# A change to a kernel

A Trainium2 kernel in raw Bass. Each change is traced through the code before it is run; then its result is given, and at the end why.

## The inputs

From the reference program:

~~~python
D_MODEL = 1024
BATCH = 1
SEQ = 256
DEPTH = 2
CHUNK = 64
Q_BLOCK = 128
ROPE_THETA = 10000.0
EPS = 1e-6
A_HEADS = 4
A_HEAD_DIM = 64
A_V_DIM = 2 * A_HEAD_DIM
B_HEADS = 8
B_KV_HEADS = 2
B_HEAD_DIM = 64
WINDOW = 128
WINDOW_CHUNKS = WINDOW // CHUNK
A_Q = A_HEADS * 2 * A_HEAD_DIM
A_K = A_HEADS * 2 * A_HEAD_DIM
A_V = A_HEADS * A_V_DIM
B_Q = B_HEADS * B_HEAD_DIM
B_K = B_KV_HEADS * B_HEAD_DIM
B_V = B_KV_HEADS * B_HEAD_DIM
L0_IN = A_Q + A_K + A_V + B_Q + B_K + B_V
L0_OUT = A_V + B_Q
L0_SPLIT = (A_Q, A_Q + A_K, A_Q + A_K + A_V, A_Q + A_K + A_V + B_Q,
            A_Q + A_K + A_V + B_Q + B_K)
C_HEADS = 16
C_Q_RANK = 256
C_KV_RANK = 128
C_NOPE = 64
C_ROPE = 32
C_V = 64
C_QK = C_NOPE + C_ROPE
C_IN = C_Q_RANK + C_KV_RANK + C_ROPE
C_OUT = C_HEADS * C_V
D_FF = 2816
N_EXPERTS = 8
TOP_K = 2
D_FF_EXPERT = 3584
kernel_name = "hybrid_diff_swa_mla_moe_trunk"
_drawn_inputs = setup_inputs
def setup_inputs(seed: int = 0) -> dict:
    key = jax.random.key(seed)
    ks = jax.random.split(key, 32)
    def w(k, shape, fan_in):
        return jax.random.normal(k, shape, jnp.float32) * fan_in ** -0.5
    def gain(k, n):
        return 1.0 + 0.05 * jax.random.normal(k, (n,), jnp.float32)
    return {
        "x": jax.random.normal(ks[0], (BATCH, SEQ, D_MODEL), jnp.float32),
        "l0_norm_attn": gain(ks[1], D_MODEL),
        "l0_w_in": w(ks[2], (D_MODEL, L0_IN), D_MODEL),
        "l0_a_q_norm": gain(ks[3], A_HEAD_DIM),
        "l0_a_k_norm": gain(ks[4], A_HEAD_DIM),
        "l0_a_lambda": 0.1 * jax.random.normal(ks[5], (4, A_HEAD_DIM), jnp.float32),
        "l0_a_subln": gain(ks[6], A_V_DIM),
        "l0_b_q_norm": gain(ks[7], B_HEAD_DIM),
        "l0_b_k_norm": gain(ks[8], B_HEAD_DIM),
        "l0_b_sinks": 0.5 * jax.random.normal(ks[9], (B_HEADS,), jnp.float32),
        "l0_w_out": w(ks[10], (L0_OUT, D_MODEL), L0_OUT),
        "l0_norm_ffn": gain(ks[11], D_MODEL),
        "l0_ffn_w_gu": w(ks[12], (D_MODEL, 2 * D_FF), D_MODEL),
        "l0_ffn_w_down": w(ks[13], (D_FF, D_MODEL), D_FF),
        "l1_norm_attn": gain(ks[14], D_MODEL),
        "l1_c_w_in": w(ks[15], (D_MODEL, C_IN), D_MODEL),
        "l1_c_q_lora_norm": gain(ks[16], C_Q_RANK),
        "l1_c_kv_lora_norm": gain(ks[17], C_KV_RANK),
        "l1_c_w_uq": w(ks[18], (C_Q_RANK, C_HEADS * C_QK), C_Q_RANK),
        "l1_c_w_ukv": w(ks[19], (C_KV_RANK, C_HEADS * (C_NOPE + C_V)), C_KV_RANK),
        "l1_c_q_norm": gain(ks[20], C_QK),
        "l1_c_k_norm": gain(ks[21], C_QK),
        "l1_c_w_out": w(ks[22], (C_OUT, D_MODEL), C_OUT),
        "l1_norm_ffn": gain(ks[23], D_MODEL),
        "l1_router": w(ks[24], (D_MODEL, N_EXPERTS), D_MODEL),
        "l1_exp_w_gu": w(ks[25], (N_EXPERTS, D_MODEL, 2 * D_FF_EXPERT), D_MODEL),
        "l1_exp_w_down": w(ks[26], (N_EXPERTS, D_FF_EXPERT, D_MODEL), D_FF_EXPERT),
    }
def setup_inputs(seed=0):
    import zlib
    import numpy as np
    out = dict(_drawn_inputs(seed))
    spreads = {}
    factors = {'l0_b_q_norm': 4.691,
     'l0_b_k_norm': 4.711,
     'l0_b_sinks': 8.0,
     'l1_c_q_lora_norm': 3.955,
     'l1_c_kv_lora_norm': 3.08,
     'l1_c_q_norm': 8.0,
     'l1_c_k_norm': 4.146}
    for name, (base, spread) in spreads.items():
        noise = np.random.default_rng([zlib.crc32(name.encode()), seed]).standard_normal(out[name].shape)
        drawn = base * np.exp(spread * noise) if base else spread * noise
        out[name] = __import__('jax').numpy.asarray(drawn.astype(out[name].dtype))
    for name, factor in factors.items():
        out[name] = (out[name] * factor).astype(out[name].dtype)
    return out
~~~

## The kernel

This version passes the check below. Parts that the changes do not touch are left out, as marked.

~~~python
import math
import numpy as np
import concourse.bass as bass
from concourse import mybir
from contextlib import ExitStack
P = 128
D = 1024
SEQ = 256
NT = SEQ // P
KC = D // P
CHUNK = 64
EPS = 1e-6
# ... lines 13 to 15 left out
ZB_Q, ZB_K, ZB_V = 1536, 2048, 2176
L0_IN = 2304
N_QK_A, N_QK_B = 16, 10
C_HEADS, C_NOPE, C_ROPE, C_V = 16, 64, 32, 64
C_QK = C_NOPE + C_ROPE
C_QR, C_KVR = 256, 128
C_IN = C_QR + C_KVR + C_ROPE
# ... lines 23 to 26 left out
COLS = 512
RING = 6
SLOTS = 3
PIECE = 2048
# ... lines 31 to 34 left out
        step = min(rows // P, PIECE // w)
# ... lines 36 to 47 left out
OUT1 = dense_pieces("w_out1", D, D)
# ... lines 49 to 53 left out
        step = PIECE // w
        for kind in ("ffn_g", "ffn_u"):
# ... lines 56 to 75 left out
NU = len(EXP)
# ... lines 77 to 84 left out
CAP = NG * GROUP
GROUPS_AT = (3, 2, 3, 3, 2, 3, 3, 2)
# ... lines 87 to 105 left out
SPLIT_BLOCKS = len(BLOCK0) - 2
SCATS = SPLIT_BLOCKS + NT
GATHER_AT = {0: (1, 2), 1: (2, 4), 3: (4, 6), 5: (6, 8)}
GATHERS = {0: (0, 1)} | {i0: (i0, i1) for i0, i1 in GATHER_AT.values()}
# ... lines 110 to 119 left out
    return max(i0 for i0 in GATHERS if i0 <= i)
# ... lines 121 to 129 left out
def scatters_before(p, i):
    if p == 0:
        return 4 * sum(at < i for at in SCATTER_AT) + (4 if i > NE else 0)
# ... lines 133 to 145 stand in the diff
SLAB_HOMES = 15
FREE_HOME = SLAB_HOMES + LATE_HOMES
EARLY_HOME = FREE_HOME + FREE_HOMES
# ... lines 149 to 201 left out
X_LORA = X_NORM2 + 4
X_MERGE1 = X_LORA + 2
# ... lines 204 to 225 left out
R_NORM0, R_QK0, R_SUB, R_NORM1, R_NORM2, R_LORA, R_KQ1, R_NORM3 = 0, 2, 10, 12, 14, 16, 18, 22
R_COLS = [1, 1] + [n for n in IN0_HEADS for _ in range(NT)] + [4, 4, 1, 1, 1, 1, 2, 2, 16, 16, 16, 16, 1, 1]
R_OFF = [sum(R_COLS[:i]) for i in range(len(R_COLS))]
def build(nc, A):
    f32, f32r, i32 = mybir.dt.float32, mybir.dt.float32r, mybir.dt.int32
    ALU, ACT, AX = mybir.AluOpType, mybir.ActivationFunctionType, mybir.AxisListType
    ctx = ExitStack()
    with ctx:
        def sb(name, shape, dt=f32):
            return ctx.enter_context(nc.sbuf_tensor(name, shape, dt))
        def sem(name):
            return ctx.enter_context(nc.semaphore(name))
# ... lines 238 to 246 left out
        homes = placed("homes", [P, 15, PIECE], f32, 0)
        x = sb("x_res", [P, NT, D])
        h = sb("h_tok", [P, NT, D])
# ... lines 250 to 254 left out
        stat = sb("stat", [P, sum(R_COLS)])
# ... lines 256 to 277 left out
        arena2 = arena[:, 6432:14624]
        arena3 = arena[:, 14624:17184]
# ... lines 280 to 294 left out
        k1 = arena1[:, 0:NT * 1536].rearrange("p (t n) -> p t n", t=NT)
# ... lines 296 to 327 left out
        gate = arena3[:, 0:1536].rearrange("p (g n) -> p g n", g=NG)
        last_weights = (triu, ones)
        raw_gains = arena3[:, D:D + 4 * HD].rearrange("p (k d) -> p k d", k=4)
        raw_lam = arena3[:, D + 256:D + 512].rearrange("p (k d) -> p k d", k=4)
# ... lines 332 to 338 stand in the diff
            if kind == "C" and i < 4:
                return PS[:, (0, 1, 6, 7)[i], :].rearrange("p (m s n) -> p m s n", m=2, s=2)
            b = 6 * (i % 2)
# ... lines 342 to 349 stand in the diff
        act = arena3[:, 1024:2048].rearrange("p (b n) -> p b n", b=2)
        hflat = h[:, :, :].rearrange("p t n -> p (t n)")
        rope_tmp = hflat[:, 1536:2048]
        q1 = (hflat[:, 0:1536], arena3[:, 1024:2560])
        tab0 = tabs[:, 0:1024].rearrange("p (k t c d) -> p k t c d", k=4, t=NT, c=2)
        tab1 = [o.rearrange("p (t c) -> p t c", t=NT) for o in (misc[:, 0:128], tabs[:, 0:128])]
        PS = ctx.enter_context(nc.psum_tensor("PS", [P, 8, COLS], f32))
        def bank(b):
            return PS[:, b, :]
# ... lines 359 to 374 left out
        tabs_built = sem("tabs_built")
        pool_step = sem("pool_step")
        dve_step = sem("dve_step")
        act_step = sem("act_step")
        squared = sem("squared")
        ms_ready = sem("ms_ready")
# ... lines 381 to 393 left out
        qk_normed = sem("qk_normed")
        qk_transposed = sem("qk_transposed")
        qkT_ready = sem("qkT_ready")
        scored = sem("scored")
        first_tile = sem("first_tile_done")
        qkT_copied = sem("qkT_copied")
        k_ready = sem("keys_ready")
        v_ready = sem("last_values_ready")
        v_copied = sem("first_values_copied")
# ... lines 403 to 408 stand in the diff
        probs_ready = sem("probs_ready")
        sums_kept = sem("first_map_sums_kept")
        sinks_ready = sem("sinks_ready")
        probs_transposed = sem("probs_transposed")
# ... lines 413 to 453 left out
        def bc(ap, axis, n):
            shape = list(ap.shape)
            return ap.unsqueeze(axis).broadcast_to(shape[:axis] + [n] + shape[axis:])
# ... lines 457 to 572 left out
        def _(pool):
            steps = [0]
            def link(ins):
                steps[0] += 1
                ins.then_inc(pool_step, 1)
                pool.wait_ge(pool_step, steps[0])
# ... lines 579 to 581 left out
            def rsqrt(r):
                pool.wait_ge(ms_ready, r + 1)
                s = stat[:, R_OFF[r]:R_OFF[r] + R_COLS[r]]
                pool.tensor_tensor(s, s, neg_half[:, 0:R_COLS[r]], ALU.pow).then_inc(rstd_ready, 1)
# ... lines 586 to 615 left out
            half = C_ROPE // 2
            for t in range(NT):
                pool.wait_ge(evacuated, 11 + t)
                pool.wait_ge(squared, 17 + t)
                kr, out, tmp = z1[:, t, C_QR + C_KVR:C_IN], k_rope[:, t, 0:32], k_rope[:, t, 32:64]
                cos, sin = tab1[1][:, t, 0:C_ROPE], tab1[1][:, t, C_ROPE:]
                link(pool.tensor_tensor(tmp[:, 0:half], kr[:, half:], sin[:, 0:half], ALU.mult))
                link(pool.tensor_tensor(tmp[:, half:], kr[:, 0:half], sin[:, half:], ALU.mult))
                link(pool.tensor_tensor(out, kr, cos, ALU.mult))
# ... lines 625 to 632 stand in the diff
            rsqrt(R_NORM3)
            rsqrt(R_NORM3 + 1)
        @block.scalar
        def _(a):
            steps = [0]
            def link(ins):
                steps[0] += 1
                ins.then_inc(act_step, 1)
                a.wait_ge(act_step, steps[0])
            def split_part(u, k):
# ... lines 643 to 647 left out
                for o0, o1, g in halves[k]:
                    hi, src = w_hi[:, u % SLOTS, o0:o1], ring[:, ring_slot(u), o0:o1]
# ... lines 650 to 666 left out
            def split_bank(i, dst, src):
                a.wait_ge(transposed, i + 1)
                a.activation(dst, src, ACT.Copy).then_inc(hi_split, 1)
# ... lines 670 to 677 left out
            def norm_square(r, t, out):
                a.activation(out, x[:, t, :], ACT.Square,
                             accum_out=stat[:, R_OFF[r + t]:R_OFF[r + t] + 1]).then_inc(squared, 1)
            def attention(s0, kind, ahead, i0):
                def exps(i):
# ... lines 683 to 693 stand in the diff
                            a.wait_ge(sinks_ready, 2 * t + j - 1)
                            a.activation(sm[:, 16:20], sm[:, 12:16], ACT.Exp)
                        for m in range(2):
# ... lines 697 to 703 stand in the diff
                    nb = (t + 1) * (1 if kind == "AB" and p < 4 else 2)
                    a.wait_ge(probs_transposed, s0 + j + 1)
                    if j >= 2:
                        a.wait_ge(pv_done, s0 + j - 1)
                    a.activation(probsT[:, j % 2, 0:nb, :],
                                 bank(2 + j % 2)[:, 0:nb * P].rearrange("p (b n) -> p b n", b=nb),
                                 ACT.Copy).then_inc(probsT_ready, 1)
                    if kind == "AB" and p == 5 and t == 0:
                        a.wait_ge(pv_done, s0 + 8 * t + 4)
                        for hd in range(A_HEADS):
                            c = R_OFF[R_SUB + t] + hd
# ... lines 715 to 730 stand in the diff
                        split_part(ahead[i] + SLOTS, k)
                    if j == 4:
                        split_half(i0, 0, 0, 5)
# ... lines 734 to 757 left out
            for i, (_, n, c0, c1, w) in enumerate(IN0):
                def task():
                    q = IN0_ORDER.index(n)
                    for t in range(NT):
                        if q == 0:
                            a.wait_ge(rstd_ready, R_NORM0 + t + 1)
                        dst, src = z[:, t, n * COLS:n * COLS + w], bank((4 + 2 * q + t) % 8)[:, 0:w]
                        if n * COLS == ZB_Q:
                            dst = dst.rearrange("p (s m d) -> p m s d", s=4, m=2)
                            src = src.rearrange("p (m s d) -> p m s d", s=4, m=2)
                        evacuate(dst, src, stat[:, R_OFF[R_NORM0 + t]:R_OFF[R_NORM0 + t] + 1])
                    if q < 4:
                        a.wait_ge(evacuated, 2 * q + 2)
                        for t in range(NT):
# ... lines 772 to 774 left out
                            if q == 3:
                                for k in range(IN0_HEADS[q]):
                                    c, o = k * HD, R_OFF[R_QK0 + 2 * q + t] + k
                                    ins = a.activation(sq[:, t * COLS + c:t * COLS + c + HD],
                                                       z[:, t, n * COLS + c:n * COLS + c + HD], ACT.Square,
                                                       accum_out=stat[:, o:o + 1])
# ... lines 781 to 817 left out
                def exps():
                    for t in range(NT):
                        if k >= 1:
                            a.wait_ge(act_ready, 2 * k)
                        else:
                            a.wait_ge(ffn_scaled, t + 1)
                        a.activation(sig[:, t, 0:w], bank(t)[:, 0:w], ACT.Tanh, scale=ffn_scale[:, t, 0:1])\
                            .then_inc(sig_ready, 1)
# ... lines 826 to 848 left out
            for t in range(NT):
# ... lines 850 to 860 left out
                for c0, c1, acc in ((0, C_QR, stat[:, o:o + 1]), (C_QR, C_QR + C_KVR, stat[:, o + 1:o + 2]),
                                    (C_QR + C_KVR, C_IN, k_rope[:, t, 64:65])):
                    ins = a.activation(hflat[:, C_IN * t + c0:C_IN * t + c1], z1[:, t, c0:c1], ACT.Square,
                                       accum_out=acc)
                ins.then_inc(squared, 1)
                split_ahead(first(IN1) + t)
            for t in range(NT):
# ... lines 868 to 874 left out
                for n in range(4):
                    src = bank(4 * t + n).rearrange("p (s n) -> p s n", n=C_NOPE + C_V)
                    a.activation(kb[:, 4 * n:4 * n + 4, 0:C_NOPE], src[:, :, 0:C_NOPE], ACT.Copy,
                                 scale=stat[:, o + 1:o + 2]).then_inc(k_ready, 1)
                a.wait_ge(k_ready, 4 * t + 4)
                if t:
                    a.wait_ge(ms_ready, R_KQ1 + 1)
# ... lines 882 to 885 left out
            def query_copies(t):
# ... lines 887 to 892 left out
                for n in range(3):
                    a.activation(q1[t][:, n * COLS:(n + 1) * COLS], bank(4 * t + n), ACT.Copy,
                                 scale=stat[:, o:o + 1]).then_inc(q_evac, 1)
            def query_squares(t):
# ... lines 897 to 903 stand in the diff
                for n in range(4):
                    src = bank(4 + n).rearrange("p (s n) -> p s n", n=C_NOPE + C_V)
                    ins = a.activation(vb[:, 4 * n:4 * n + 4, :], src[:, :, C_NOPE:], ACT.Copy,
                                       scale=stat[:, o + 1:o + 2])
# ... lines 908 to 929 stand in the diff
            for g in range(2):
                a.wait_ge(transposed, X_NORM3 + 2 * g + 1)
# ... lines 932 to 935 left out
            for t in range(NT):
                o = R_OFF[R_NORM3 + t]
                a.wait_ge(rstd_ready, R_NORM3 + t + 1)
                a.activation(h[:, t, :], x[:, t, :], ACT.Copy, scale=stat[:, o:o + 1]).then_inc(h_ready, 1)
            a.wait_ge(router_step, 1)
            for t in range(NT):
                o = R_OFF[R_NORM3 + t]
                a.activation(rt[:, NE * t:NE * (t + 1)], rt[:, 16 + NE * t:16 + NE * (t + 1)], ACT.Exp,
                             scale=stat[:, o:o + 1]).then_inc(logit_exp, 1)
            def copy_tokens(i0):
                i0, i1 = GATHERS[i0]
                n, banks = SLOT0[i1] - SLOT0[i0], gather_banks(i0, i1)
                per_bank = KC // len(banks)
                xT = tokens_in[:, 0:KC * n].rearrange("p (c n) -> p c n", c=KC)
                for q, b in enumerate(banks):
                    a.wait_ge(gathered, gathered_through(i0) - len(banks) + q + 1)
# ... lines 952 to 1048 left out
        def _(v):
            steps = [0]
            def link(ins):
                steps[0] += 1
                ins.then_inc(dve_step, 1)
                v.wait_ge(dve_step, steps[0])
            def split_part(u, k):
                halves = piece_halves(u)
                v.wait_ge(hi_ready, 2 * u + (k + 1 if len(halves) == 2 else 2))
                for o0, o1, g in halves[k]:
                    lo, src = w_lo[:, u % SLOTS, o0:o1], ring[:, ring_slot(u), o0:o1]
# ... lines 1060 to 1078 left out
            def split_bank(i, dst, hi, src):
                v.wait_ge(hi_split, i + 1)
                v.tensor_tensor(dst, src, hi.bitcast(f32), ALU.subtract).then_inc(lo_split, 1)
# ... lines 1082 to 1092 left out
            def mean_square(r, inv, cols=None):
                s = stat[:, R_OFF[r]:R_OFF[r] + R_COLS[r]]
                v.tensor_scalar(s, s, inv, EPS, ALU.mult, ALU.add).then_inc(ms_ready, 1)
# ... lines 1096 to 1108 stand in the diff
                s = stat[:, R_OFF[r]:R_OFF[r] + nh]
                link(v.tensor_scalar(q_scale[:, 0, t, c0:c0 + nh], s, scale, None, ALU.mult))
                link(v.tensor_scalar(q_scale[:, 1, t, c0:c0 + nh], s, -scale, None, ALU.mult))
            def attention(s0, kind, ahead, i0):
                def front(i):
                    t, j = i // 4, i % 4
                    nk = P * (t + 1)
                    sc = scores_of(kind, i)
                    fields = small[kind][:, i % (2 if kind == "AB" else 4), :].rearrange("p (f m s) -> p f m s", m=2, s=2)
                    scale = q_scale[:, 1, t, 4 * j:4 * j + 4].rearrange("p (s m) -> p m s", s=2)
                    v.wait_ge(scored, s0 // 2 + i + 1)
                    ins = v.memset(sc[0:CHUNK, :, :, nk - CHUNK:nk], NEG)
                    if kind == "AB" and j >= 2:
                        if t == 1:
                            link(ins)
                            ins = v.memset(sc[CHUNK:P, :, :, 0:CHUNK], NEG)
                        link(ins)
                        link(v.tensor_reduce(fields[:, 0], sc[:, :, :, 0:nk], AX.X, ALU.max))
                        link(v.tensor_tensor(fields[:, 5], fields[:, 0], scale, ALU.mult))
                        v.tensor_tensor(fields[:, 1], fields[:, 5], sink_of(1, j), ALU.min).then_inc(bias_ready, 1)
                        v.wait_ge(bias_ready, s0 // 2 + i + 1)
                        v.tensor_tensor(fields[:, 3], fields[:, 1], sink_of(0, j), ALU.add)\
                            .then_inc(sinks_ready, 1)
                    else:
                        link(ins)
                        link(v.tensor_reduce(fields[:, 0], sc[:, :, :, 0:nk], AX.X, ALU.max))
                        v.tensor_tensor(fields[:, 1], fields[:, 0], scale, ALU.mult).then_inc(bias_ready, 1)
                def sink_of(k, j):
                    return sinks[:, k, :].rearrange("p (m s) -> p m s", m=2)[:, :, 2 * j - 4:2 * j - 2]
                def back(i):
                    t, j = i // 4, i % 4
                    nk = P * (t + 1)
                    sm = small[kind][:, i % (2 if kind == "AB" else 4), :]
# ... lines 1142 to 1150 stand in the diff
                        link(v.reciprocal(rinv[:, t, 0:8].rearrange("p (m s) -> p m s", m=2)[:, :, 2 * j - 4:2 * j - 2],
                                          fields[:, 2]))
                    else:
                        link(v.reciprocal(sm[:, 26:28], sm[:, 10:12]))
                        link(v.scalar_tensor_tensor(out=sm[:, 28:30], in0=sm[:, 26:28], scalar=lam[:, 4:5],
                                                    in1=sm[:, 8:10], op0=ALU.mult, op1=ALU.mult))
                        for s in range(2):
                            p0, p1 = probs[:, i % 2, s, 0, 0:nk], probs[:, i % 2, s, 1, 0:nk]
                            v.scalar_tensor_tensor(out=p0, in0=p1, scalar=sm[:, 28 + s:29 + s], in1=p0,
                                                   op0=ALU.mult, op1=ALU.add).then_inc(probs_ready, 1)
                        v.scalar_tensor_tensor(out=rinv[:, t, 8 + 2 * j:10 + 2 * j], in0=sm[:, 8:10], scalar=EPS,
                                               in1=sm[:, 8:10], op0=ALU.mult, op1=ALU.mult).then_inc(sums_kept, 1)
                    if kind == "AB" and i == 3:
                        sub_mean(0)
                def sub_mean(t):
# ... lines 1166 to 1168 left out
                    v.scalar_tensor_tensor(out=sub, in0=sub, scalar=1.0 / A_VD, in1=rinv[:, t, 8:8 + A_HEADS],
                                           op0=ALU.mult, op1=ALU.add).then_inc(ms_ready, 1)
                def final(t, g):
                    v.wait_ge(pv_done, s0 + 8 * t + 4 * g + 4)
                    if kind == "AB" and g:
                        ins = v.tensor_tensor(h[:, t, 512:1024].rearrange("p (s n) -> p s n", n=HD),
                                              bank(5).rearrange("p (s n) -> p s n", n=HD),
                                              bc(rinv[:, t, 0:8], 2, HD), ALU.mult)
                    elif kind == "AB":
                        o = R_OFF[R_SUB + t]
                        v.wait_ge(rstd_ready, R_SUB + t + 1)
                        ha = h[:, t, 0:512].rearrange("p (s n) -> p s n", n=A_VD)
                        ins = v.tensor_tensor(ha, bank(4).rearrange("p (s n) -> p s n", n=A_VD),
                                              bc(stat[:, o:o + 4], 2, A_VD), ALU.mult)
                    else:
                        ins = v.tensor_tensor(h[:, t, g * 512:(g + 1) * 512].rearrange("p (s n) -> p s n", n=C_V),
                                              bank(4 + g).rearrange("p (s n) -> p s n", n=C_V),
# ... lines 1186 to 1205 stand in the diff
                    front(0)
                    front(1)
                for j in range(4 if kind == "C" else 0, 8):
# ... lines 1209 to 1216 left out
                    if kind == "AB" and j == 6:
                        v.wait_ge(pv_done, s0 + 12)
# ... lines 1219 to 1221 left out
                        v.tensor_reduce(stat[:, o:o + A_HEADS], h[:, 1, 512:1024].rearrange("p (s n) -> p s n", n=A_VD),
                                        AX.X, ALU.add).then_inc(squared, 1)
# ... lines 1224 to 1236 left out
            def add_residual(t, n, b):
                xs = x[:, t, n * COLS:(n + 1) * COLS]
                v.tensor_tensor(xs, xs, b, ALU.add).then_inc(x_updated, 1)
            def residual(pieces, k, between):
                u0 = first(pieces)
                v.wait_ge(early_out, 1 if pieces is OUT0 else 2)
# ... lines 1243 to 1396 left out
            for t in range(NT):
# ... lines 1398 to 1402 left out
                v.tensor_scalar(stat[:, o + 1:o + 2], stat[:, o + 1:o + 2], 1.0 / C_KVR, EPS, ALU.mult, ALU.add)\
                    .then_inc(ms_ready, 1)
                split_ahead(first(IN1) + t)
            v.wait_ge(tabs_built, 2)
            half = C_ROPE // 2
            def key_sums(t):
# ... lines 1409 to 1413 left out
                v.tensor_scalar(s, s, k_rope[:, t, 64:65], 1.0 / C_QK, ALU.add, ALU.mult).then_inc(ms_ready, 1)
            def key_heads(t):
# ... lines 1416 to 1420 left out
                v.tensor_tensor(kb[:, :, C_NOPE:], bc(k_rope[:, t, 0:C_ROPE], 1, C_HEADS), bc(s, 2, C_ROPE), ALU.mult)\
                    .then_inc(qk_normed, 1)
            def values(t):
                vb = v1[:, t, :].rearrange("p (s n) -> p s n", n=C_V)
                o = R_OFF[R_LORA + t]
                for n in range(4):
                    src = bank(4 * t + n).rearrange("p (s n) -> p s n", n=C_NOPE + C_V)
                    v.wait_ge(k_ready, 4 * t + n + 1)
                    ins = v.tensor_scalar(vb[:, 4 * n:4 * n + 4, :], src[:, :, C_NOPE:], stat[:, o + 1:o + 2], None,
                                          ALU.mult)
                ins.then_inc(v_copied, 1)
# ... lines 1432 to 1448 stand in the diff
                    v.tensor_copy(dst, src).then_inc(qkT_copied, 1)
            def query_scales(t):
                v.wait_ge(rstd_ready, R_KQ1 + NT + t + 1)
                query_scale(t, 0, R_KQ1 + NT + t, C_HEADS, C_QK ** -0.5)
            for t in range(NT):
                v.wait_ge(rstd_ready, R_LORA + t + 1)
                if t == 0:
                    values(t)
                key_sums(t)
# ... lines 1458 to 1469 stand in the diff
                v.wait_ge(transposed, X_NORM3 + 2 * g + 2)
                v.tensor_copy(x_cols[:, 4 * g:4 * g + 4, P:2 * P], bank(2 + g).rearrange("p (c n) -> p c n", c=4))\
# ... lines 1472 to 1502 left out
            def add_scattered(n, b, e=None):
                v.wait_ge(scattered, per(n + 1, e, 4))
                xs = x[:, n % 2, n % 4 // 2 * COLS:(n % 4 // 2 + 1) * COLS]
                v.tensor_tensor(xs, xs, bank(b), ALU.add).then_inc(scat_added, 1)
# ... lines 1507 to 1694 left out
        def _(pe):
# ... lines 1696 to 1722 left out
            def chunk_products(u, t, out, k0, k1):
                c0, w = STREAM[u][2], STREAM[u][4]
                s = u % SLOTS
                for c in range(k0, k1):
                    o = (c - c0) * w
                    piece_wait(u, o)
# ... lines 1729 to 1746 stand in the diff
                            if kind == "AB":
                                r = slice(m * HD, (m + 1) * HD)
                                q = qkT0[r, p if p < 4 else 8 + p - 4, t * P:(t + 1) * P]
                                kk = qkT0[r, 4 + p if p < 4 else 12, 0:nk]
                            else:
                                q = qT1[0:C_QK, 2 * p + m, t * P:(t + 1) * P]
                                kk = kT1[0:C_QK, 2 * p + m, 0:nk]
                            ins = pe.matmul(scores_of(kind, i)[:, m, s, :], q, kk, start=True, stop=True)
                    ins.then_inc(scored, 1)
                def transposes(i):
                    t, p = i // 8, i % 8
                    maps = 1 if kind == "AB" and p < 4 else 2
                    if maps == 1:
                        pe.wait_ge(probs_ready, 4 * t + p + 1)
                    else:
# ... lines 1762 to 1767 stand in the diff
                            ins = pe.transpose(bank(2 + i % 2)[:, j * P:(j + 1) * P],
                                               probs_of(kind, i // 2)[:, i % 2, m, b * P:(b + 1) * P], ident[:, :])
                    ins.then_inc(probs_transposed, 1)
# ... lines 1771 to 1776 stand in the diff
                        pe.wait_ge(lo_split, i0 + 1)
                    maps = 1 if kind == "AB" and p < 4 else 2
                    for m in range(maps):
                        if kind == "AB" and p < 4:
                            out = bank(4)[:, p * P:(p + 1) * P]
                            col, w = ZA_V + p * A_VD, A_VD
                        elif kind == "AB":
                            hd = p - 4 + 4 * m
                            out = bank(5)[:, hd * HD:(hd + 1) * HD]
                            col, w = ZB_V + m * HD, HD
                        else:
                            hd = 2 * p + m
                            out = bank(4 + hd // 8)[:, (hd % 8) * C_V:(hd % 8 + 1) * C_V]
                            col, w = hd * C_V, C_V
                        for b in range(t + 1):
                            vv = (z if kind == "AB" else v1)[:, b, col:col + w]
# ... lines 1793 to 1813 stand in the diff
                        for _ in range(FILL_LATE[kind]):
# ... lines 1815 to 1827 stand in the diff
                chunk_products(u0, 0, bank(0), 1, 2)
                for g in range(2):
# ... lines 1830 to 1832 left out
                pe.wait_ge(lo_split, i0 + 2)
# ... lines 1834 to 1853 left out
            for t in range(NT):
                pe.wait_ge(qk_normed, 3 + t)
                for g in range(4):
                    for j in range(4 * g, min(4 * g + 4, 13)):
                        if j < 8:
                            src = z[:, t, j * P:(j + 1) * P]
                        else:
                            src = z[:, t, ZB_Q + (j - 8) * P:ZB_Q + (j - 7) * P]
                        ins = pe.transpose(bank(4 * t + g)[:, (j % 4) * P:(j % 4 + 1) * P], src, ident[:, :])
                    ins.then_inc(qk_transposed, 1)
            pe.wait_ge(qkT_ready, 4)
            pe.wait_ge(qkT_copied, 4)
# ... lines 1866 to 1971 left out
            for t in range(NT):
                pe.wait_ge((v_copied, v_ready)[t], 1)
                for n in range(len(UQ)):
# ... lines 1975 to 1980 left out
                                      c == 0, c == C_QR // P - 1)
                    if t:
# ... lines 1983 to 2008 stand in the diff
                    pe.matmul(bank(b)[:, 0:SEQ], x_cols[:, 0, 0:P], x_cols[:, 0, :], start=True, stop=True)
            def logits(half):
# ... lines 2011 to 2041 left out
            def gather(i0):
                pe.wait_ge(h_ready, NT)
                i0, i1 = GATHERS[i0]
                n, banks = SLOT0[i1] - SLOT0[i0], gather_banks(i0, i1)
# ... lines 2046 to 2082 left out
            def transpose_scatters():
                pe.wait_ge(onehot_ready, MARKS + NT)
                for b in range(6):
                    s0, s1 = BLOCK0[b], BLOCK0[b + 1]
# ... lines 2087 to 2229 left out
    src = {"w_in0": "l0_w_in", "w_out0": "l0_w_out", "w_in1": "l1_c_w_in", "w_uq": "l1_c_w_uq", "w_ukv": "l1_c_w_ukv",
           "w_out1": "l1_c_w_out", "ffn_g": "l0_ffn_w_gu", "ffn_u": "l0_ffn_w_gu", "ffn_d": "l0_ffn_w_down"}
# ... lines 2232 to 2264 left out
    for n, (kind, k, c) in enumerate(EXP):
# ... lines 2266 to 2288 left out
    lead = np.ones((P, 2), np.float32)
# ... lines 2290 to 2304 left out
~~~

## The check

Each version is built for the chip and then run in the instruction-level simulator with its race detector on. The run must end, and the outputs must be finite and agree with the reference within bounds. A version can fail by a data race, a semaphore race, a deadlock, NaN or inf, wrong values, a read of memory that it has not written, or a refusal by the build. The simulator fills memory that was never written with NaN and refuses most reads of bytes that still belong to an earlier tile.

## Change 1, to the kernel above

~~~diff
--- before.py
+++ after.py
@@ -133,13 +133,13 @@
     return 4 * len(SCATTER_AT) + 4 + 4 * (NE + 1) * (p - 1) + 4 * i
 STREAM = IN0 + OUT0 + FFN + IN1 + UKV + UQ + OUT1
 FILL_LATE = {"AB": 3, "C": 0}
-FILL = {"AB": (9, 3, 3, 3, 7), "C": (3, 3, 3, 3, 1)}
+FILL = {"AB": (9, 3, 3, 3, 7), "C": (0, 0, 0, 0, 1)}
 SCAT_BANKS = (3, 4, 5, 7)
 ADD_BANKS = (3, 4, 5, 7)
 LAST_BANKS = (0, 1, 2, 6)
-LAST_QUERY_BANKS = (0, 1, 6, 7)
+HEAD_BANKS = {(0, 0): (0, 1, 2, 3), (0, 1): (4, 5, 6, 7), (1, 0): (2, 3, 4, 5), (1, 1): (0, 1, 6, 7)}
 SLAB = 1152
-HI_AHEAD = {"AB": {}, "C": {0: (0, 0), 3: (0, 1), 4: (1, 0), 5: (1, 1)}}
+HI_AHEAD = {"AB": {}, "C": {3: (0, 0), 4: (0, 1), 5: (1, 0), 6: (1, 1)}}
 LO_AHEAD = {"AB": {2: (0, 0), 3: (0, 1)}, "C": {4: (0, 0), 5: (0, 1)}}
 LO_LATE = {"AB": ((1, 0), (1, 1)), "C": ((1, 0), (1, 1))}
 U0 = len(STREAM)
@@ -332,7 +332,7 @@
         raw_gains1 = tabs[:, 512:704].rearrange("p (k d) -> p k d", k=2)
         sq = arena3[:, 0:1024]
         k_sq = arena3[:, 0:1024]
-        q_sq = arena2[:, 2560:4096]
+        q_sq = (arena2[:, 2560:4096].rearrange("p (b n) -> p b n", b=2), homes[:, 12:14, 768:1536])
         probs = arena3[:, 0:2048].rearrange("p (b s m n) -> p b s m n", b=2, s=2, m=2)
         def scores_of(kind, i):
             nk = P * (i // 4 + 1)
@@ -342,8 +342,8 @@
             return PS[:, b:b + 2, :].rearrange("p m (s n) -> p m s n", s=2)[:, :, :, 0:nk]
         def probs_of(kind, i):
             if kind == "C" and i < 4:
-                o = 512 * (i % 2)
-                return arena3[:, o:o + 512].rearrange("p (s m n) -> p s m n", s=2, m=2)
+                part = (arena3[:, 0:512], arena3[:, 512:1024], hflat[:, 1024:1536], rope_tmp)[i]
+                return part.rearrange("p (s m n) -> p s m n", s=2, m=2)
             return probs[:, i % 2, :, :, 0:P * (i // 4 + 1)]
         probsT = tabs[:, 0:1024].rearrange("p (b m n) -> p b m n", b=2, m=4)
         sig = arena3[:, 0:1024].rearrange("p (b n) -> p b n", b=2)
@@ -403,6 +403,7 @@
         key_rotated = sem("key_rotated")
         q_evac = sem("q_evac")
         q_squared = sem("q_squared")
+        last_rotated = sem("last_rotated")
         bias_ready = sem("bias_ready")
         exp_done = sem("exp_done")
         probs_summed = sem("probs_summed")
@@ -625,8 +626,20 @@
                 link(pool.tensor_tensor(out, out, tmp, ALU.add))
                 pool.tensor_scalar(k_rope[:, t, 64:65], k_rope[:, t, 64:65], C_QK * EPS, None, ALU.add)\
                     .then_inc(key_rotated, 1)
-            for r in range(R_KQ1, R_NORM3):
+            for r in range(R_KQ1, R_KQ1 + NT + 1):
                 rsqrt(r)
+            zt = q1[1].rearrange("p (s n) -> p s n", n=C_QK)
+            tmp = rope_tmp.rearrange("p (s n) -> p s n", n=C_ROPE)
+            cos, sin = tab1[0][:, 1, 0:C_ROPE], tab1[0][:, 1, C_ROPE:]
+            pool.wait_ge(q_evac, 6)
+            pool.wait_ge(qk_normed, 6)
+            link(pool.tensor_tensor(tmp[:, :, 0:half], zt[:, :, C_NOPE + half:], bc(sin[:, 0:half], 1, C_HEADS), ALU.mult))
+            link(pool.tensor_tensor(tmp[:, :, half:], zt[:, :, C_NOPE:C_NOPE + half], bc(sin[:, half:], 1, C_HEADS),
+                                    ALU.mult))
+            pool.wait_ge(q_squared, 2)
+            link(pool.tensor_tensor(zt[:, :, C_NOPE:], zt[:, :, C_NOPE:], bc(cos, 1, C_HEADS), ALU.mult))
+            pool.tensor_tensor(zt[:, :, C_NOPE:], zt[:, :, C_NOPE:], tmp, ALU.add).then_inc(last_rotated, 1)
+            rsqrt(R_KQ1 + NT + 1)
             pool.wait_ge(merged, 8)
             pool.engine_nop().then_inc(scatT_ready, 1)
             pool.engine_nop().then_inc(tabs_built, 1)
@@ -683,11 +696,14 @@
                     t, j = i // 4, i % 4
                     nk = P * (t + 1)
                     a.wait_ge(bias_ready, s0 // 2 + i + 1)
-                    if i >= 2:
-                        before = 4 if kind == "C" and i == 4 else i - 1
-                        a.wait_ge(probs_transposed, s0 + 2 * before)
-                        if kind == "C":
-                            a.wait_ge(probs_summed, before)
+                    if kind == "C" and i == 3:
+                        a.wait_ge(last_rotated, 1)
+                    elif kind == "C" and i == 5:
+                        a.wait_ge(qk_transposed, 24)
+                    elif i >= 2 and not (kind == "C" and i == 2):
+                        a.wait_ge(probs_transposed, s0 + (4 if kind == "C" and i == 4 else 2 * i - 2))
+                        if kind == "C" and i > 5:
+                            a.wait_ge(probs_summed, i - 5)
                     sm = small[kind][:, i % (2 if kind == "AB" else 4), :]
                     for s in range(2):
                         if kind == "AB" and j >= 2 and s == 1:
@@ -697,7 +713,7 @@
                             o, c = 2 * m + s, 4 * j + 2 * s + m
                             ins = a.activation(probs_of(kind, i)[:, s, m, :], scores_of(kind, i)[:, m, s, :], ACT.Exp,
                                                bias=sm[:, 4 + o:5 + o], scale=q_scale[:, 0, t, c:c + 1],
-                                               accum_out=sm[:, 8 + o:9 + o] if kind == "AB" else None)
+                                               accum_out=sm[:, 8 + o:9 + o] if kind == "AB" or t == 0 else None)
                         ins.then_inc(exp_done, 1)
                 def copy_probs(j):
                     t, p = j // 8, j % 8
@@ -715,16 +731,26 @@
                             ins = a.activation(h[:, t, hd * P:(hd + 1) * P], bank(4)[:, hd * P:(hd + 1) * P],
                                                ACT.Square, accum_out=stat[:, c:c + 1])
                         ins.then_inc(squared, 1)
+                def copies(j):
+                    copy_probs(2 * j)
+                    copy_probs(2 * j + 1)
+                def first_steps():
+                    transposed_heads(1, 0, range(2))
+                    copies(0)
+                    transposed_heads(1, 1, range(1))
+                    exps(2)
+                    copies(1)
+                    exps(3)
+                    exps(4)
+                    copies(2)
+                    transposed_heads(1, 1, range(2, 3))
                 exps(0)
                 exps(1)
-                for j in range(8):
-                    copy_probs(2 * j)
-                    copy_probs(2 * j + 1)
-                    if kind == "C" and j == 2:
-                        last_heads()
-                    elif j + 2 < 8:
-                        if kind == "C" and j == 3:
-                            exps(4)
+                if kind == "C":
+                    first_steps()
+                for j in range(3 if kind == "C" else 0, 8):
+                    copies(j)
+                    if j + 2 < 8:
                         exps(j + 2)
                     if j in HI_AHEAD[kind]:
                         i, k = HI_AHEAD[kind][j]
@@ -897,7 +923,7 @@
                 a.wait_ge(q_evac, 3 * t + 3)
                 if t:
                     a.wait_ge(ms_ready, R_KQ1 + NT + 1)
-                a.activation(q_sq, q1[t], ACT.Square).then_inc(q_squared, 1)
+                a.activation(q_sq[t], q1[t].rearrange("p (b n) -> p b n", b=2), ACT.Square).then_inc(q_squared, 1)
             def last_values():
                 vb = v1[:, 1, :].rearrange("p (s n) -> p s n", n=C_V)
                 o = R_OFF[R_LORA + 1]
@@ -908,22 +934,17 @@
                 ins.then_inc(v_ready, 1)
             def transposed_heads(t, q, groups):
                 for g in groups:
-                    src = bank(LAST_QUERY_BANKS[g] if t and q else 4 * t + g)[0:C_QK, :].rearrange("p (s n) -> p s n", s=4)
-                    a.wait_ge(qk_transposed, 8 + 8 * q + 4 * t + g + 1)
+                    src = bank(HEAD_BANKS[t, q][g])[0:C_QK, :].rearrange("p (s n) -> p s n", s=4)
+                    a.wait_ge(qk_transposed, 8 + 8 * t + 4 * q + g + 1)
                     a.activation((kT1, qT1)[q][0:C_QK, 4 * g:4 * g + 4, t * P:(t + 1) * P], src, ACT.Copy,
                                  scale=gains[0:C_QK, G_QK:G_QK + 1] if q else 1.0).then_inc(qkT_ready, 1)
-            def last_heads():
-                transposed_heads(1, 1, range(3))
             last_values()
             query_copies(0)
             query_squares(0)
             query_copies(1)
             transposed_heads(0, 0, range(3))
+            transposed_heads(0, 1, range(3))
             query_squares(1)
-            transposed_heads(1, 0, range(3))
-            transposed_heads(0, 1, range(2))
-            a.wait_ge(ms_ready, R_KQ1 + 2 * NT)
-            transposed_heads(0, 1, range(2, 4))
             attention(16, "C", [first(UQ) + i for i in range(len(UQ))], X_MERGE1)
             for i in range(len(OUT1) - 2):
                 after(first(OUT1) + i)
@@ -1096,13 +1117,15 @@
             def norm_mean(r, nsq, t):
                 v.wait_ge(squared, nsq + t + 1)
                 mean_square(r + t, 1.0 / D)
-            def rotate(zt, nh, width, lead, half, cos, sin):
+            def rotate(zt, nh, width, lead, half, cos, sin, between=None):
                 s = zt.rearrange("p (s n) -> p s n", n=width)
                 tmp = rope_tmp[:, 0:nh * 2 * half].rearrange("p (s n) -> p s n", n=2 * half)
                 link(v.tensor_tensor(tmp[:, :, 0:half], s[:, :, lead + half:lead + 2 * half],
                                      bc(sin[:, 0:half], 1, nh), ALU.mult))
                 link(v.tensor_tensor(tmp[:, :, half:2 * half], s[:, :, lead:lead + half],
                                      bc(sin[:, half:2 * half], 1, nh), ALU.mult))
+                if between:
+                    between()
                 link(v.tensor_tensor(s[:, :, lead:], s[:, :, lead:], bc(cos, 1, nh), ALU.mult))
                 return v.tensor_tensor(s[:, :, lead:], s[:, :, lead:], tmp, ALU.add)
             def query_scale(t, c0, r, nh, scale):
@@ -1142,9 +1165,10 @@
                     fields = sm.rearrange("p (f m s) -> p f m s", m=2, s=2)
                     v.wait_ge(exp_done, s0 + 2 * i + 2)
                     if kind == "C":
-                        v.tensor_reduce(fields[:, 2], probs_of(kind, i).rearrange("p s m n -> p m s n"),
-                                        AX.X, ALU.add).then_inc(probs_summed, 1)
-                        v.wait_ge(probs_summed, i + 1)
+                        if t == 1:
+                            v.tensor_reduce(fields[:, 2], probs_of(kind, i).rearrange("p s m n -> p m s n"),
+                                            AX.X, ALU.add).then_inc(probs_summed, 1)
+                            v.wait_ge(probs_summed, i - 3)
                         link(v.reciprocal(rinv[:, t, 4 * j:4 * j + 4].rearrange("p (s m) -> p m s", s=2), fields[:, 2]))
                     elif j >= 2:
                         link(v.tensor_tensor(fields[:, 2], fields[:, 2], fields[:, 4], ALU.add))
@@ -1186,20 +1210,25 @@
                                               bc(rinv[:, t, 8 * g:8 * g + 8], 2, C_V), ALU.mult)
                     ins.then_inc(merged, 1)
                 def first_steps():
-                    for i in range(3):
-                        front(i)
+                    front(0)
+                    transposed_heads(0, 1, 3)
+                    front(1)
+                    query_sums(1)
+                    transposed_heads(1, 0, 2)
+                    transposed_heads(1, 0, 3)
+                    front(2)
                     back(0)
                     front(3)
-                    query_heads(1)
+                    transposed_heads(1, 1, 1)
                     back(1)
+                    query_scales(1)
+                    front(4)
+                    final(0, 0)
                     back(2)
-                    final(0, 0)
-                    transposed_heads(1, 1)
-                    query_scales(1)
+                    transposed_heads(1, 1, 3)
                     back(3)
-                    front(4)
+                    front(5)
                     final(0, 1)
-                    front(5)
                 if kind == "C":
                     first_steps()
                 else:
@@ -1432,17 +1461,18 @@
             def query_sums(t):
                 r = R_KQ1 + NT + t
                 v.wait_ge(q_squared, t + 1)
-                link(v.tensor_reduce(stat[:, R_OFF[r]:R_OFF[r] + C_HEADS],
-                                     q_sq.rearrange("p (s n) -> p s n", n=C_QK), AX.X, ALU.add))
+                link(v.tensor_reduce(stat[:, R_OFF[r]:R_OFF[r] + C_HEADS].rearrange("p (b s) -> p b s", b=2),
+                                     q_sq[t].rearrange("p b (s n) -> p b s n", n=C_QK), AX.X, ALU.add))
                 mean_square(r, 1.0 / C_QK)
-            def query_heads(t):
-                rotated = rotate(q1[t], C_HEADS, C_QK, C_NOPE, half, tab1[0][:, t, 0:C_ROPE], tab1[0][:, t, C_ROPE:])
+            def query_heads(t, between):
+                v.wait_ge(q_evac, 3 * t + 3)
+                rotated = rotate(q1[t], C_HEADS, C_QK, C_NOPE, half, tab1[0][:, t, 0:C_ROPE], tab1[0][:, t, C_ROPE:],
+                                 between)
                 return rotated.then_inc(qk_normed, 1)
-            def transposed_heads(t, q):
-                g = 3
-                src = bank(LAST_QUERY_BANKS[g] if t and q else 4 * t + g)[0:C_QK, :].rearrange("p (s n) -> p s n", s=4)
+            def transposed_heads(t, q, g):
+                src = bank(HEAD_BANKS[t, q][g])[0:C_QK, :].rearrange("p (s n) -> p s n", s=4)
                 dst = (kT1, qT1)[q][0:C_QK, 4 * g:4 * g + 4, t * P:(t + 1) * P]
-                v.wait_ge(qk_transposed, 8 + 8 * q + 4 * t + g + 1)
+                v.wait_ge(qk_transposed, 8 + 8 * t + 4 * q + g + 1)
                 if q:
                     v.tensor_scalar(dst, src, gains[0:C_QK, G_QK:G_QK + 1], None, ALU.mult).then_inc(qkT_copied, 1)
                 else:
@@ -1458,12 +1488,9 @@
                 if t == 0:
                     split_ahead(first(UKV))
             key_heads(0)
-            query_sums(0)
+            query_heads(0, lambda: query_sums(0))
+            transposed_heads(0, 0, 3)
             key_heads(1)
-            transposed_heads(0, 0)
-            query_heads(0)
-            query_sums(1)
-            transposed_heads(1, 0)
             query_scales(0)
             attention(16, "C", [first(UQ) + i for i in range(len(UQ))], X_MERGE1)
             def copy_half(g):
@@ -1729,18 +1756,20 @@
                     ins = product(out, hT_hi[:, c, t * P:(t + 1) * P], hT_lo[:, c, t * P:(t + 1) * P],
                                   w_hi[:, s, o:o + w], w_lo[:, s, o:o + w], c == 0, c == KC - 1)
                 return ins
-            def attention(s0, kind, pieces, i0, between=None):
+            def attention(s0, kind, pieces, i0, heads=None):
                 m0, u0 = s0 // 4, first(pieces)
                 def scores(i):
                     t = i // 4
                     nk = P * (t + 1)
-                    if kind == "C" and i < 4:
-                        pe.wait_ge(qkT_ready, 11 + i)
-                        if i == 3:
-                            pe.wait_ge(qkT_copied, 6)
+                    if kind == "C" and i < 3:
+                        pe.wait_ge(qkT_ready, 8 + i)
+                    elif kind == "C" and i == 3:
+                        pe.wait_ge(qkT_copied, 6)
+                    elif kind == "C" and i < 6:
+                        pe.wait_ge(qkT_ready, 9 + i)
+                        pe.wait_ge(qkT_copied, 5 + i)
                     elif i >= 2:
-                        before = {4: 2, 5: 4}.get(i, i - 1) if kind == "C" else i - 1
-                        pe.wait_ge(exp_done, s0 + 2 * before)
+                        pe.wait_ge(exp_done, s0 + 2 * i - 2)
                     for s in range(2):
                         p = 2 * (i % 4) + s
                         for m in range(2):
@@ -1762,6 +1791,8 @@
                         pe.wait_ge(exp_done, s0 + i + 1)
                     if i >= 2:
                         pe.wait_ge(probsT_ready, s0 + i - 1)
+                    elif kind == "C":
+                        pe.wait_ge(qkT_ready, 11 + i)
                     for m in range(maps):
                         for b in range(t + 1):
                             j = m * (t + 1) + b
@@ -1771,6 +1802,8 @@
                 def values(i):
                     t, p = i // 8, i % 8
                     pe.wait_ge(probsT_ready, s0 + i + 1)
+                    if kind == "C" and i == 0:
+                        pe.wait_ge(qkT_copied, 8)
                     if i == 8:
                         pe.wait_ge(merged, m0 + 1)
                     if i == 12:
@@ -1793,21 +1826,41 @@
                             ins = pe.matmul(out, probsT[:, i % 2, m * (t + 1) + b, :], vv,
                                             start=b == 0, stop=b == t)
                     ins.then_inc(pv_done, 1)
+                def step(i):
+                    transposes(2 * i)
+                    transposes(2 * i + 1)
+                def outputs(i):
+                    values(2 * i)
+                    values(2 * i + 1)
+                def first_steps():
+                    heads(1, 0)
+                    scores(2)
+                    scores(3)
+                    step(0)
+                    pe.wait_ge(exp_done, s0 + 4)
+                    pe.wait_ge(last_rotated, 1)
+                    heads(1, 1, range(2))
+                    outputs(0)
+                    step(1)
+                    scores(4)
+                    outputs(1)
+                    step(2)
+                    outputs(2)
+                    pe.wait_ge(exp_done, s0 + 8)
+                    heads(1, 1, range(2, 4))
+                    step(3)
+                    scores(5)
+                    outputs(3)
                 scores(0)
                 scores(1)
                 if kind == "C":
-                    scores(2)
-                    scores(3)
-                for i in range(8):
+                    first_steps()
+                for i in range(4 if kind == "C" else 0, 8):
                     if i < len(FILL[kind]):
                         keep_clock(2, FILL[kind][i])
-                    if i + 2 < 8 and (kind == "AB" or i > 3):
+                    if i + 2 < 8:
                         scores(i + 2)
-                    transposes(2 * i)
-                    transposes(2 * i + 1)
-                    if kind == "C" and i == 3:
-                        pe.wait_ge(qkT_ready, 17)
-                        scores(4)
+                    step(i)
                     if i == 5:
                         pe.wait_ge(exp_done, s0 + 14)
                         transpose_half(h, 0, 1, 1)
@@ -1815,13 +1868,7 @@
                             pe.matmul(bank(0)[:, 0:SEQ], ident[:, :], x[:, 0, 0:SEQ], start=True, stop=True)
                     if i == 7:
                         chunk_products(u0, 0, bank(0), 0, 1)
-                    values(2 * i)
-                    values(2 * i + 1)
-                    if kind == "C" and i == 2:
-                        between()
-                    if kind == "C" and i == 3:
-                        pe.wait_ge(qkT_copied, 7)
-                        scores(5)
+                    outputs(i)
                     if i == 4:
                         pe.wait_ge(merged, m0 + 2)
                         transpose_half(h, 0, 0, 5)
@@ -1983,26 +2030,24 @@
                         ins.then_inc(used, 1)
                     elif n == len(UQ) - 1:
                         ins.then_inc(first_tile, 1)
-            def transpose_heads1(src, banks):
-                for g in range(4):
+            def transpose_heads1(t, q, groups=range(4)):
+                src = q1[t] if q else k1[:, t, :]
+                if (t, q) == (1, 0):
+                    pe.wait_ge(qk_normed, 7)
+                    pe.wait_ge(qkT_copied, 5)
+                for g in groups:
                     for j in range(4):
                         hd = 4 * g + j
-                        ins = pe.transpose(bank(banks[g])[0:C_QK, j * P:(j + 1) * P],
+                        ins = pe.transpose(bank(HEAD_BANKS[t, q][g])[0:C_QK, j * P:(j + 1) * P],
                                            src[:, hd * C_QK:(hd + 1) * C_QK], ident[:, :])
                     ins.then_inc(qk_transposed, 1)
-            for t in range(NT):
-                pe.wait_ge(qk_normed, 5 + t)
-                pe.wait_ge(q_evac, 3 * t + 3)
-                transpose_heads1(k1[:, t, :], range(4 * t, 4 * t + 4))
-            pe.wait_ge(qk_normed, 7)
-            pe.wait_ge(qkT_ready, 7)
-            pe.wait_ge(qkT_copied, 5)
-            transpose_heads1(q1[0], range(4))
-            def last_heads():
-                pe.wait_ge(qk_normed, 8)
-                pe.wait_ge(exp_done, 16 + 8)
-                transpose_heads1(q1[1], LAST_QUERY_BANKS)
-            attention(16, "C", OUT1, X_MERGE1, last_heads)
+            pe.wait_ge(qk_normed, 5)
+            pe.wait_ge(q_evac, 3)
+            transpose_heads1(0, 0)
+            pe.wait_ge(qk_normed, 6)
+            pe.wait_ge(q_evac, 6)
+            transpose_heads1(0, 1)
+            attention(16, "C", OUT1, X_MERGE1, transpose_heads1)
             rest_of_out(OUT1, X_MERGE1, 9, (0, 2))
             def token_clock(b, n):
                 for _ in range(n):
~~~

### Trace

1. Hunks in order.
- FILL["C"] is zeroed for i<4. HEAD_BANKS replaces LAST_QUERY_BANKS. HI_AHEAD["C"] moves to j=3..6.
- q_sq becomes two buffers: arena2 2560:4096 and homes 12:14, columns 768:1536.
- probs_of for C, i=2,3 moves to hflat 1024:1536 and rope_tmp. A semaphore last_rotated is added.
- Pool rotates q1[1] and then runs the last rsqrt.
- ACT: new exps waits, accum_out at t==0, first_steps, loop from j=3, head copies reordered.
- DVE: rotate gets `between`, sums only at t==1, first_steps rewritten, query_sums reshaped.
- PE: new scores waits, qkT_ready 11+i, qkT_copied 8, first_steps, heads transposed in order (0,0), (0,1), (1,0), (1,1).

2. Counter bases. Layer 0 leaves qk_transposed 8, qkT_ready 4, qkT_copied 4, qk_normed 4.
- PE now makes qk_transposed 9-12, 13-16, 17-20, 21-24. This matches `8 + 8 * t + 4 * q + g + 1`.
- qk_normed: key_heads(0) 5, query_heads(0) 6, key_heads(1) 7.
- ACT qkT_ready: (0,0) g0-2 gives 5-7, (0,1) g0-2 gives 8-10, (1,0) g0-1 gives 11-12, (1,1) g0 gives 13, g2 gives 14.
- DVE qkT_copied: (0,0,3) 5, (0,1,3) 6, (1,0,2) 7, (1,0,3) 8, (1,1,1) 9, (1,1,3) 10.
Every group is copied exactly once. Each of these semaphores has one incrementing engine in the printed code.

3. Banks for the head transposes.
- (0,0) uses 0-3: q_evac 3 frees 0-2, and v_copied 1 was waited on earlier for bank 3.
- (0,1) uses 4-7: q_evac 6 frees 4-6, and v_ready 1 frees 7.
- (1,0) uses 2-5. Bank 2 needs qkT_ready 7, and banks 4 and 5 need 8 and 9. scores(0) and scores(1), issued before it, waited for 8 and 9. Bank 3 is closed by `pe.wait_ge(qkT_copied, 5)`.
- (1,1) g0,1 uses 0,1 after `exp_done, s0 + 4`; g2,3 uses 6,7 after `exp_done, s0 + 8`.

4. Scores.
- i=0,1,2 wait for 8,9,10. Those counts mean q group i is copied, with bank 0, 1 or 6 free.
- i=3 waits for copied 6, giving both group 3 copies and bank 7.
- i=4 covers banks 0,1: ready 13 (bank 0 read by ACT) and copied 9 (bank 1 read by DVE). Key group 0 at t=1 is ready 11.
- i=5 covers banks 6,7: ready 14 and copied 10. Key group 1 is 12 and query group 1 is copied 9.
- i=6 waits for exp_done s0+10, meaning exps(4) is over.
Operands and banks are covered.

5. Do probability transposes or values collide with head copies? transposes(0) and (1) write banks 2 and 3, holding (1,0) g0,g1, and wait for ready 11 and 12. values(0) writes bank 4, holding (1,0) g2, and bank 5 holds g3. `pe.wait_ge(qkT_copied, 8)` covers both. keep_clock(2, 1) at i=4 follows values(6), which waited for the bank 2 copy. No collision.

6. Probability buffers.
- exps(2) overwrites q1[0]'s tail with no wait of its own. It follows bias_ready 11, then scored 11, and PE issued scores(2) after the (0,1) transposes. The Trainium skill's tensor engine page says matmuls complete in program order, so those reads are over.
- exps(3) overwrites rope_tmp, which Pool still uses until its last add; `a.wait_ge(last_rotated, 1)` closes that.
- exps(4) writes arena3 0:1024, probs 0 and 1. It waits for probs_transposed s0+4. DVE formerly read them too, but back at t==0 no longer does.
- exps(5) writes 1024:2048, the head of q1[1], after qk_transposed 24.
- exps(6) waits for transposed s0+10 and summed 1, which is back(4). exps(7) takes s0+12 and 2.

7. Sums. accum_out goes to column 8+2m+s, and fields[:,2] is columns 8:12 in (m s) order, the same place. Each ACTIVATE adds over one head's 128 keys. Slots are i%4; front(4) follows back(0), front(5) follows back(1). Values agree. At t==1, summed goes 1..4 and the wait is i-3.

8. The removed wait `ms_ready, R_KQ1 + 2 * NT` guarded late qT1 groups, probably because q_sq shared those bytes. Could ACT's copy of (0,1) g2 overwrite q_sq[0] before DVE sums it? The copy needs qk_transposed 15, hence qk_normed 6, hence query_heads(0)'s last add. `between()` ran before it, and its reduce is linked. Closed. q_sq[1] is elsewhere, so its later sum is not exposed in arena2.

9. Who else uses homes 12 and 13, columns 768:1536? ACT writes 2×768 elements after its three q_evac copies for t=1, and query_sums(1) reads them after q_squared 2. The placement of ring, w_hi, w_lo and early expert loads is left out. If these were w_lo slots, the UQ products are over and OUT1's low split comes later on DVE, after the sum; a DMA target could race. The printed lines cannot decide this.

10. Pool rotation. It waits for q_evac 6 and for qk_normed 6 (DVE finished with rope_tmp). Cross terms go to tmp, and `q_squared, 2` precedes the in-place write of zt. Intermediate ops are linked. All operands are SBUF, so the GpSimd PSUM ban is met. PE waits for last_rotated before heads(1,1). For q1[0], DVE now waits for q_evac 3, and its in-place write follows q_squared 1. Shapes: 16×16 halves, [P,2,8] sum output against [P,2,8,96] input.

11. Deadlock walk.
- DVE query_heads(0) needs q_squared 1, already issued by ACT. ACT query_squares(1) needs ms_ready 21 from that sum. Pool's rsqrt(20) gives rstd 21 before its rotation.
- DVE: front(0), copy 6, front(1), sums(1), copies 7 and 8 (PE heads(1,0)), front(2), back(0), front(3).
- PE step(0) needs ready 11, 12 from ACT after exps(1). Then last_rotated needs only q_squared 2.
- ACT copies(0), copy 13, exps(2), copies(1). PE outputs(0), step(1), scores(4) need 13 and 9, both reachable.
- DVE query_scales(1) needs rstd 22; sums(1) is past. front(4) releases exps(4). ACT copies(2) needs PE step(2), whose exp_done s0+6 is exps(2).
- PE heads g2,3 need exps(3); then ready 14, copied 10, scores(5), front(5), exps(5). outputs(3) needs copies(3), the first act of ACT's j=3.
- DVE final(0,0) and final(0,1) wait for pv_done s0+4 and s0+8, both issued without needing DVE beyond that point.
No cycle appears.

12. HI_AHEAD. ACT splits (0,0) at j=3 and (0,1) at j=4; DVE takes the low halves at j=4 and j=5. exps(6) at ACT j=4 needs only front(6) and back(4). Late halves follow at ACT j=5,6; where DVE runs LO_LATE is left out.

13. Weighing. No fault is found in the counters, banks or values. The riskiest accesses are q_sq[1] in homes, whose neighbours are unseen, and exps(3) over rope_tmp, closed by `a.wait_ge(last_rotated, 1)`. If something fails, a data race on the homes region is the likeliest. The forecast is a pass.

Verdict before the run: it passes the check (chance of passing: 77 in 100).

### Result

The version passed the check. It also gave the right result on a Trainium2 chip.

## Why change 1 passed

A near version failed with a data race:

~~~text
RaceCondition: Single-core race (core 0)
READ(h_tok) without proper synchronization with prior op WRITE(h_tok) which is Activation instruction #343, but this READ is only synchronized with Activation instructions through #338.
Prior Instruction I-4085 : ACT Activation wait:S[tabs_built]>=2 out=[dt.float32@h_tok_set:[[2048, 128], [1, 512]]] in=[dt.float32@PS_set:[[4096, 128], [1, 512]], 0, dt.float32@stat_set+66:[[136, 128], [1, 1]], 0] func=ActivationFunctionType.Copy  update:S[q_evac]++1
[cut]
~~~

From that version to this one:

~~~diff
--- before.py
+++ after.py
@@ -1466,4 +1466,5 @@
                 mean_square(r, 1.0 / C_QK)
             def query_heads(t, between):
+                v.wait_ge(q_evac, 3 * t + 3)
                 rotated = rotate(q1[t], C_HEADS, C_QK, C_NOPE, half, tab1[0][:, t, 0:C_ROPE], tab1[0][:, t, C_ROPE:],
                                  between)
~~~

The tightest new place is the start of DVE's rotation of `q1[0]`. Before the change, `query_sums(0)` ran ahead of `query_heads(0)`, and its `v.wait_ge(q_squared, t + 1)` came after ACT's three query copies and the square that reads them. That wait protected the rotation in the earlier kernel.

The change passes the sum as `between`, and `rotate` calls it only after the two cross products. Those two products already read `s`, the view of `q1[0]` in `hflat`, which is `h_tok`. The q_squared wait therefore comes too late for them. `v.wait_ge(q_evac, 3 * t + 3)`, with t=0, waits for all three copies first. The later in-place multiply still follows the q_squared wait, so ACT's square sees unrotated values.

The near version lacks only that line. Its message names an ACT Copy that writes 512 columns of `h_tok` and increments `q_evac`, instruction #343, while the read is ordered only through #338. The message does not name the reader. It is likely the first cross product in `rotate`.

The deciding rule is in the message: a read must be synchronized with the prior write. The code supplies it through `q_evac`. The Trainium skill also states that engines run in parallel and synchronize only through semaphores.

The trace in hindsight. The forecast was right. Step 10 holds the deciding fact, "For q1[0], DVE now waits for q_evac 3", but only in passing. The trace never says that moving the sum behind the cross products makes this wait necessary, and step 13 ranks other accesses as riskier.

Step 12 is false in "needs only front(6) and back(4)": exps(6) also waits for `probs_transposed` at s0+10, as step 6 had it.

Step 8 guessed why the removed `ms_ready` wait existed, since the place of `qT1` is left out. Step 9 rested on unseen homes users. The pass shows no race reported there in the simulator, and the chip run gave the right result.

To carry over. When a reduction is moved into the middle of a routine, check whether the wait inside it also ordered the reads that now come before it, and find the explicit wait that replaces it.
